# A change to a kernel

A Trainium2 kernel in Tile. Each change is traced through the code before it is run; then its result is given, and at the end why.

## The inputs

From the reference program:

~~~python
D_MODEL = 1024
BATCH = 1
SEQ = 512
DEPTH = 2
GRID_W = 64
CTX_LEN = 256
CONV_DIM = 512
CONV_K = 31
ML_HEADS = 4
ML_HEAD_DIM = 128
ML_DIM = ML_HEADS * ML_HEAD_DIM
ML_CHUNK = 128
MLA_HEADS = 8
QK_NOPE = 64
QK_ROPE = 32
V_HEAD = 64
Q_LORA = 768
KV_LORA = 256
ROPE_THETA = 10000.0
ROPE_FREQ = QK_ROPE // 4
MLA_SCALE = (QK_NOPE + QK_ROPE) ** -0.5
Q_BLOCK = 128
D_FF = 4 * D_MODEL
N_BRANCH = 3
LN_EPS = 1e-5
COLS = (2 * CONV_DIM, 3 * ML_DIM, ML_DIM, 4 * ML_HEADS, Q_LORA, KV_LORA, QK_ROPE, N_BRANCH * D_MODEL)
IN_SPLITS = tuple(int(s) for s in np.cumsum(COLS)[:-1])
N_IN = int(sum(COLS))
OFF_GIF = COLS[0] + COLS[1] + COLS[2]
kernel_name = 'hybrid_conv_mlstm_mla_block'
~~~

The reference program's inputs, by name, type and shape:

~~~text
x: float32 [1, 512, 1024]
c: float32 [1, 1024]
ctx: float32 [1, 256, 1024]
c_ctx: float32 [1024]
w_mod: float32 [2, 1024, 6144]
b_mod: float32 [2, 6144]
w_in: float32 [2, 1024, 7216]
b_in: float32 [2, 7216]
w_dw: float32 [2, 31, 512]
b_dw: float32 [2, 512]
conv_norm_g: float32 [2, 512]
conv_norm_b: float32 [2, 512]
w_conv_out: float32 [2, 512, 1024]
mlstm_norm_g: float32 [2, 512]
w_mlstm_out: float32 [2, 512, 1024]
q_norm_g: float32 [2, 768]
w_uq: float32 [2, 768, 768]
kv_norm_g: float32 [2, 256]
w_ukv: float32 [2, 256, 1024]
w_mla_out: float32 [2, 512, 1024]
w_out: float32 [2, 1024, 1024]
b_out: float32 [2, 1024]
ln1_g: float32 [2, 1024]
ln1_b: float32 [2, 1024]
w1: float32 [2, 1024, 4096]
b1: float32 [2, 4096]
w2: float32 [2, 4096, 1024]
b2: float32 [2, 1024]
ln2_g: float32 [2, 1024]
ln2_b: float32 [2, 1024]
~~~

## The kernel

This version passes the check below. Parts that the changes do not touch are left out, as marked.

~~~python
import math
import numpy as np
import concourse.bass as bass
import concourse.tile as tile
from concourse import mybir
F32 = mybir.dt.float32
F32R = mybir.dt.float32r
AF = mybir.ActivationFunctionType
OP = mybir.AluOpType
AX = mybir.AxisListType
L, D, S, SC = 2, 1024, 512, 256
T = S + SC
NT = T // 128
CD, CK, FF = 512, 31, 4096
MH = 4
AH, NOPE, ROPE, QK = 8, 64, 32, 96
QL, KVL = 768, 256
GRID_W, THETA = 64, 10000.0
EPS = 1e-5
ALPHA = (2 * L) ** 0.25
KSCALE = 128.0 ** -0.5
ASCALE = QK ** -0.5
BIG = 1e30
MT_VAL, MT_GATE, MT_K, MT_Q, MT_O, MT_CQ, MT_CKV, MT_G = 0, 4, 8, 12, 16, 20, 26, 28
N_MT = 52
VG0, VG1 = 272, 288
COLS = [("b_in", N_MT), ("b_mod", 48), ("w_dw", 4 * CK), ("b_dw", 4), ("cn_g", 4), ("cn_b", 4), ("ml_g", 4),
        ("qn_g", 6), ("kvn_g", 2), ("b_out", 8), ("ln1_g", 8), ("ln1_b", 8), ("b1", 32), ("b2", 8),
        ("ln2_g", 8), ("ln2_b", 8)]
OFF, _o = {}, 0
for _n, _w in COLS:
    OFF[_n] = _o
    _o += _w
N_COLS = _o
def build(tc, I, out, dbg=None):
    nc = tc.nc
    V, A, G, PE = nc.vector, nc.scalar, nc.gpsimd, nc.tensor
    from contextlib import ExitStack
    ctx = ExitStack()
    cp = ctx.enter_context(tc.tile_pool(name="const", bufs=1))
    wp = ctx.enter_context(tc.tile_pool(name="w", bufs=3))
    gp = ctx.enter_context(tc.tile_pool(name="gen", bufs=35))
    vp = ctx.enter_context(tc.tile_pool(name="v", bufs=12))
    mp = ctx.enter_context(tc.tile_pool(name="mw", bufs=8))
    sp = ctx.enter_context(tc.tile_pool(name="small", bufs=6))
    pp = ctx.enter_context(tc.tile_pool(name="psum", bufs=1, space=bass.MemoryType.PSUM))
    dp = ctx.enter_context(tc.tile_pool(name="dram", bufs=1, space=bass.MemoryType.DRAM))
    def slot(name, dt=F32):
        return gp.tile([128, T], dt, name=name, tag="s")
    def vtile(name):
        return vp.tile([128, 4, 129], F32, name=name, tag="v")
    def wtile(name):
        return mp.tile([128, 512], F32, name=name, tag="m")
    def pg():
        return pp.tile([128, T], F32, name="pg", tag="g", bufs=2)
    def pt():
        return pp.tile([128, 512], F32, name="pt", tag="t", bufs=4)
    def load(src, n):
        t = wp.tile([128, 1152], F32, name="wr", tag="wr")
        nc.sync.dma_start(t[:, :n], src)
        return t[:, :n]
    def mload(src):
        n = src.shape[1]
        t = mp.tile([128, 512], F32, name="ml", tag="m")
        nc.sync.dma_start(t[:, :n], src)
        return t[:, :n]
    def small(n, name, bufs=6):
        return sp.tile([128, n], F32, name=name, bufs=bufs)
    cst = cp.tile([128, 640], F32, name="cst")
    ident, mask_f, mask_b = cst[:, 0:128], cst[:, 128:256], cst[:, 256:384]
    sel_f, sel_b = cst[:, 384:512], cst[:, 512:640]
    cc = cp.tile([128, 8, 2], F32, name="cc")
    nc.sync.dma_start(cc, I["cvec"])
    rope_t = cp.tile([128, 4, 2, ROPE], F32, name="rope_t")
    cols = [cp.tile([128, N_COLS], F32, name=f"cols{l}") for l in range(L)]
    ones = cp.tile([128, 1], F32, name="ones")
    G.memset(ones, 1.0)
    mhalf = cp.tile([128, 4], F32, name="mhalf")
    G.memset(mhalf, -0.5)
    def col(l, name, i):
        o = OFF[name] + i
        return cols[l][:, o:o + 1]
    def colv(l, name, n):
        return cols[l][:, OFF[name]:OFF[name] + n]
    def late_loads():
        nc.sync.dma_start(cols[1], I["cols"][1])
        nc.sync.dma_start(rope_t, I["rope"])
    sil = cp.tile([128, 8, 32], F32, name="sil")
    G.memset(sil, 0.0)
    ct = small(16, "ct", 1)
    A.activation(ct, cc.rearrange("p a b -> p (a b)"), AF.Tanh, scale=0.5)
    ch = small(16, "ch", 1)
    V.tensor_scalar(ch, cc.rearrange("p a b -> p (a b)"), 0.5, None, op0=OP.mult)
    V.scalar_tensor_tensor(sil[:, :, 0:2], ct.rearrange("p (a b) -> p a b", b=2), 1.0,
                           ch.rearrange("p (a b) -> p a b", b=2), op0=OP.add, op1=OP.mult)
    MC = [cp.tile([128, 48, 2], F32, name=f"mod{l}") for l in range(L)]
    def mod_pieces(l, r, order=((0, 1, 2, 3),)):
        for gs in order:
            ps = pt()
            for k in range(8):
                for i, g in enumerate(gs):
                    w = wtile("wm")
                    c0 = r * 2048 + g * 512
                    nc.sync.dma_start(w, I["w_mod"][l, k * 128:(k + 1) * 128, c0:c0 + 512])
                    PE.matmul(ps[32 * i:32 * i + 32, :], sil[:, k, :], w, start=(k == 0), stop=(k == 7),
                              tile_position=(0, 32 * i))
                    if i % 2:
                        yield
            ng = len(gs)
            rows = wtile("modrows")
            A.copy(rows[:32 * ng], ps[:32 * ng])
            p2 = pt()
            for t in range(4):
                PE.transpose(p2[:, t * 32 * ng:(t + 1) * 32 * ng], rows[:32 * ng, t * 128:(t + 1) * 128],
                             ident[:32 * ng, :32 * ng])
            o = OFF["b_mod"] + r * 16
            st = gs[1] - gs[0]
            gsl = slice(gs[0], gs[-1] + 1, st)
            V.tensor_tensor(MC[l][:, r * 16:(r + 1) * 16, :].rearrange("p (g t) v -> p g t v", g=4)[:, gsl],
                            p2[:, :128 * ng].rearrange("p (t g j) -> p g t j", t=4, g=ng)[:, :, :, 0:2],
                            cols[l][:, o:o + 16].rearrange("p (g t o) -> p g t o", g=4, o=1)[:, gsl]
                            .to_broadcast([128, ng, 4, 2]), op=OP.add)
    def bc2(ap):
        n = ap.shape[1]
        return ap.rearrange("p (n o) -> p n o", o=1).to_broadcast([128, n, 2])
    def pcol(name):
        return cp.tile([128, 8, 2], F32, name=name)
    def affine(l, name, g, b, sc, sh):
        p, q = pcol(name + "p"), pcol(name + "q")
        V.scalar_tensor_tensor(p, sc, 1.0, bc2(g), op0=OP.add, op1=OP.mult)
        V.scalar_tensor_tensor(q, sc, 1.0, bc2(b), op0=OP.add, op1=OP.mult)
        V.tensor_tensor(q, q, sh, op=OP.add)
        return p, q
    def plan():
        for l in range(L):
            ng = 3 if l < L - 1 else 2
            fm = lambda i, e=V: (("fm", l, i), I["w_in_fm"][l, i], 1024, e)
            k4 = lambda nm, i: ((nm, l, i), I[nm][l, i], 1024, V)
            for j in range(4):
                yield fm(MT_VAL + j)
                yield fm(MT_GATE + j)
            for i, m in enumerate((VG0, VG0, VG1, VG1)):
                yield ("w_vg", l, i), I["w_vg"][l, i, :, :4 * m], 4 * m, V
            for i in range(MT_K, MT_K + 8):
                yield fm(i)
            for i in range(MT_G, MT_G + 24):
                yield fm(i, G)
            for i in range(MT_O, MT_O + 4):
                yield fm(i, G)
            for nm in ("w_co", "w_mo"):
                for i in range(4):
                    yield k4(nm, i)
            for i in (MT_CKV, MT_CKV + 1, *range(MT_CQ, MT_CQ + 6)):
                yield fm(i)
            for i in range(2):
                yield k4("w_ukv", i)
            for i in range(4):
                yield ("w_uq", l, i), I["w_uq"][l, i], 1152, V
            for i in range(4):
                yield k4("w_ao", i)
            for _ in range(ng):
                for i in range(8):
                    yield k4("w_out", i)
            for f in range(8):
                for j in range(4):
                    yield k4("w1", 4 * f + j)
                for _ in range(ng if f == 7 else 1):
                    for i in range(4):
                        yield ("w2", l, f, i), I["w2"][l, f, i], 1024, V
    LOOK = 2
    todo, staged = plan(), []
    def ahead(k):
        while len(staged) < k:
            p = next(todo, None)
            if p is None:
                return
            staged.append((p[0], wload(*p[1:])))
    def wget(*key):
        ahead(1)
        k, w = staged.pop(0)
        assert k == key, (k, key)
        ahead(LOOK)
        return w
    def wload(src, n, eng):
        r = wp.tile([128, 1152], F32, name="wr", tag="wr")
        nc.sync.dma_start(r[:, :n], src)
        h = wp.tile([128, 1152], F32R, name="wh", tag="wh")
        lo = wp.tile([128, 1152], F32R, name="wl", tag="wl")
        A.copy(h[:, :n], r[:, :n])
        eng.tensor_sub(lo[:, :n], r[:, :n], h[:, :n])
        return h, lo
    def mm3(ps, hs, ls, xh, xl, first, last):
        PE.matmul(ps, hs, xh, start=first, stop=False)
        PE.matmul(ps, hs, xl, start=False, stop=False)
        PE.matmul(ps, ls, xh, start=False, stop=last)
    def split(name, src, n):
        h, lo = slot(name + "h", F32R), slot(name + "l", F32R)
        A.copy(h[:, :n], src)
        V.tensor_sub(lo[:, :n], src, h[:, :n])
        return h, lo
    def gemm(w, koff, nk, act, spec):
        ps = pg()
        if isinstance(spec, int):
            spec = [(0, 512, 0), (512, spec, 512)][:1 + (spec > 512)]
        for c0, c1, o in spec:
            for k in range(nk):
                a, b = (koff + k) * 128, (koff + k + 1) * 128
                mm3(ps[:, o:o + c1 - c0], w[0][:, a:b], w[1][:, a:b], act[k][0][:, c0:c1], act[k][1][:, c0:c1],
                    k == 0, k == nk - 1)
        return ps
    def ln_groups(src, nk, groups, emit, base=0):
        for tts in groups:
            ns = []
            for tt in tts:
                c0 = tt * 128 - base
                pss, st = [], small(12, "st")
                for hf in range(nk // 4):
                    ps = pt()
                    for i in range(4):
                        PE.transpose(ps[:, i * 128:(i + 1) * 128], src[hf * 4 + i][:, c0:c0 + 128], ident)
                    V.bn_stats(st[:, hf * 6:(hf + 1) * 6], ps)
                    pss.append(ps)
                mv = small(2, "mv")
                V.bn_aggr(mv, st[:, :6 * (nk // 4)])
                rs = small(2, "rs")
                V.tensor_scalar(rs[:, 0:1], mv[:, 1:2], EPS, None, op0=OP.add)
                G.tensor_tensor(rs[:, 0:1], rs[:, 0:1], mhalf[:, 0:1], op=OP.pow)
                V.scalar_tensor_tensor(rs[:, 1:2], mv[:, 0:1], -1.0, rs[:, 0:1], op0=OP.mult, op1=OP.mult)
                row = []
                for ps in pss:
                    n = wtile("ln")
                    A.activation(n, ps, AF.Identity, bias=rs[:, 1:2], scale=rs[:, 0:1])
                    row.append(n)
                ns.append(row)
            if emit is None:
                yield tts, ns
                continue
            c0, c1 = tts[0] * 128, tts[-1] * 128 + 128
            for k in range(nk):
                ps = pt()
                for i, tt in enumerate(tts):
                    PE.transpose(ps[:, i * 128:(i + 1) * 128],
                                 ns[i][k // 4][:, (k % 4) * 128:(k % 4 + 1) * 128], ident)
                emit(k, c0, c1, ps[:, :c1 - c0])
        return
    def ln_fm(src, nk, groups, emit, base=0):
        for _ in ln_groups(src, nk, groups, emit, base):
            pass
    mods = iter(())
    def pull(k):
        for _ in range(k):
            next(mods, None)
    xs_dram = dp.tile([8, 128, T], F32, name="xs_dram")
    z_dram = dp.tile([3, 8, 128, T], F32, name="z_dram")
    from itertools import chain
    GX, GC = [0, 1, 2, 3], [4, 5]
    one_sc = pcol("one_sc")
    u = []
    xin = []
    for hf in range(2):
        pieces = mod_pieces(0, 0, ((hf, 2 + hf),))
        for _ in range(8):
            next(pieces)
        if not hf:
            nc.sync.dma_start(cst, I["consts"])
            nc.sync.dma_start(cols[0], I["cols"][0])
        next(pieces, None)
        for k in range(4 * hf, 4 * hf + 4):
            t = slot("x0")
            nc.sync.dma_start(t, I["xc"][k])
            xin.append(t)
            if k < 2:
                ahead(k + 1)
        k4 = slice(4 * hf, 4 * hf + 4)
        V.tensor_scalar(one_sc[:, k4], MC[0][:, 8 + 4 * hf:12 + 4 * hf, :], 1.0, None, op0=OP.add)
        for k in range(4 * hf, 4 * hf + 4):
            x0 = xin[k]
            uf = slot("uf")
            for v, (c0, c1) in enumerate(((0, S), (S, T))):
                A.activation(uf[:, c0:c1], x0[:, c0:c1], AF.Identity, bias=MC[0][:, k, v:v + 1],
                             scale=one_sc[:, k, v:v + 1])
            u.append(split("u", uf, T))
    late_loads()
    hbin = []
    for l in range(L):
        t = cp.tile([128, N_MT], F32, name=f"hbin{l}")
        V.tensor_scalar(t, colv(l, "b_in", N_MT), 0.5, None, op0=OP.mult)
        hbin.append(t)
    kb, bg = [], []
    for l in range(L):
        t = cp.tile([128, 4], F32, name=f"kb{l}")
        V.tensor_scalar(t, colv(l, "b_in", N_MT)[:, MT_K:MT_K + 4], KSCALE, None, op0=OP.mult)
        kb.append(t)
        t = cp.tile([128, 8], F32, name=f"bg{l}")
        V.tensor_tensor(t, colv(l, "b_in", N_MT)[:, MT_CQ:MT_CQ + 8], colv(l, "qn_g", 8), op=OP.mult)
        bg.append(t)
    hcn = []
    for l in range(L):
        t = cp.tile([128, 8], F32, name=f"hcn{l}")
        V.tensor_scalar(t, colv(l, "cn_g", 8), 0.5, None, op0=OP.mult)
        hcn.append(t)
    for l in range(L):
        full = l < L - 1
        n = T if full else S
        groups = [GX, GC] if full else [GX]
        qts = sum(groups, [])
        segs = [(0, S), (S, T)] if full else [(0, S)]
        tg_ = [([0, 1], 0, 0, 256), ([2, 3], 0, 256, 512)] + ([(GC, 1, S, T)] if full else [])
        split_spec = [(a, b, a) for _, _, a, b in tg_]
        if l == 0:
            mods = chain(mod_pieces(0, 1), mod_pieces(0, 2))
        B = lambda i: col(l, "b_in", i)
        HB = lambda i: hbin[l][:, i:i + 1]
        resid = I["xc"] if l == 0 else xs_dram
        def win(i, cols_n):
            return gemm(wget("fm", l, i), 0, 8, u, cols_n)
        bvg = cp.tile([128, VG0 + VG1], F32, name=f"bvg{l}", tag="bvg")
        nc.sync.dma_start(bvg, I["b_vg"][l:l + 1, :].to_broadcast([128, VG0 + VG1]))
        hc, ca = [], []
        for j in range(4):
            ps = win(MT_VAL + j, n)
            val = slot("val")
            A.activation(val[:, :n], ps[:, :n], AF.Identity, bias=HB(MT_VAL + j), scale=0.5)
            ps = win(MT_GATE + j, n)
            tg = slot("tg")
            A.activation(tg[:, :n], ps[:, :n], AF.Tanh, bias=HB(MT_GATE + j), scale=0.5)
            h = slot("hc")
            V.scalar_tensor_tensor(h[:, :n], tg[:, :n], 1.0, val[:, :n], op0=OP.add, op1=OP.mult)
            hc.append(h)
            pull(4)
        def conv_taps():
            for j in range(4):
                acc = slot("ca")
                ca.append(acc)
                wd = lambda t: col(l, "w_dw", j * CK + t)
                h = hc[j]
                V.tensor_scalar(acc[:, :n], h[:, :n], wd(15), col(l, "b_dw", j), op0=OP.mult, op1=OP.add)
                for d in [x for i in range(1, 16) for x in (-i, i)]:
                    for s0, s1 in ((0, S), (S, n)):
                        if s1 <= s0:
                            continue
                        a, b = max(s0, s0 - d), min(s1, s1 - d)
                        V.scalar_tensor_tensor(acc[:, a:b], h[:, a + d:b + d], wd(15 + d), acc[:, a:b],
                                               op0=OP.mult, op1=OP.add)
                    yield
        taps = conv_taps()
        def some_taps(k):
            for _ in range(k):
                next(taps, None)
        vt = []
        for tt in range(NT):
            t = vtile("vt")
            G.memset(t[:, :, 128:129], 1.0)
            vt.append(t)
        gt = slot("gt").rearrange("p (t j) -> p t j", t=NT)
        G.memset(gt, 0.0)
        kr = cp.tile([128, NT, ROPE], F32, name=f"kr{l}", tag="kr")
        for hf, w_n in ((0, VG0), (1, VG1)):
            ws = [wget("w_vg", l, hf * 2 + q) for q in range(2)]
            for tt in range(NT):
                ps = pg()
                t0 = tt * 128
                for k in range(8):
                    wh, wl = ws[k // 4]
                    a, b = (k % 4) * w_n, (k % 4 + 1) * w_n
                    uh, ul = u[k]
                    o = ps[:, :w_n]
                    PE.matmul(o, uh[:, t0:t0 + 128], wh[:, a:b], start=(k == 0), stop=False)
                    PE.matmul(o, uh[:, t0:t0 + 128], wl[:, a:b], start=False, stop=False)
                    PE.matmul(o, ul[:, t0:t0 + 128], wh[:, a:b], start=False, stop=(k == 7))
                bo = hf * VG0
                V.tensor_tensor(vt[tt][:, 2 * hf:2 * hf + 2, 0:128], ps[:, 0:256].rearrange("p (h d) -> p h d", h=2),
                                bvg[:, bo:bo + 256].rearrange("p (h d) -> p h d", h=2), op=OP.add)
                if hf == 0:
                    V.tensor_tensor(gt[:, tt, :].rearrange("p (g j) -> p g j", g=4)[:, :, 0:4],
                                    ps[:, 256:272].rearrange("p (g j) -> p g j", g=4),
                                    bvg[:, 256:272].rearrange("p (g j) -> p g j", g=4), op=OP.add)
                else:
                    V.tensor_tensor(kr[:, tt, :], ps[:, 256:288], bvg[:, VG0 + 256:VG0 + 288], op=OP.add)
        R = slot("rows")
        for tts in ([0, 1, 2, 3], [4, 5]):
            ps = pt()
            for i, tt in enumerate(tts):
                PE.transpose(ps[:, i * 128:(i + 1) * 128], gt[:, tt, :], ident)
            c0, c1 = tts[0] * 128, tts[-1] * 128 + 128
            A.copy(R[:, c0:c1], ps[:, :c1 - c0])
        r36 = slice(0, 36)
        li, fr = R[r36], R[64:100]
        lf = slot("lf")[r36]
        ab = slot("ab")[r36]
        A.activation(ab, fr, AF.Abs)
        A.activation(ab, ab, AF.Exp, scale=-1.0)
        ln = slot("lnr")[r36]
        A.activation(ln, ab, AF.Ln, bias=1.0)
        nd = slot("ndr")[r36]
        V.tensor_scalar(nd, ab, 1.0, None, op0=OP.add)
        V.scalar_tensor_tensor(nd, nd, 1.0, ab, op0=OP.subtract, op1=OP.subtract)
        V.tensor_scalar(lf, fr, 0.0, None, op0=OP.min)
        V.tensor_sub(lf, lf, ln)
        V.tensor_tensor(lf, lf, nd, op=OP.add)
        bc = ab
        zero = nd
        V.memset(zero, 0.0)
        for tt in range(NT):
            a, b = tt * 128, tt * 128 + 128
            V.tensor_tensor_scan(bc[0:4, a:b], lf[0:4, a:b], zero[0:4, a:b], 0.0, op0=OP.add, op1=OP.add)
            rv = slice(b - 1, a - 1 if a else None, -1)
            V.tensor_tensor_scan(bc[32:36, rv], lf[32:36, rv], zero[32:36, rv], 0.0, op0=OP.add, op1=OP.add)
        m = ln
        V.memset(m, 0.0)
        V.tensor_tensor_scan(m[0:4, S:T], lf[0:4, S:T], li[0:4, S:T], 0.0, op0=OP.add, op1=OP.max)
        V.tensor_tensor_scan(m[0:4, 0:S], lf[0:4, 0:S], li[0:4, 0:S], m[0:4, T - 1:T], op0=OP.add, op1=OP.max)
        V.tensor_tensor_scan(m[32:36, ::-1], lf[32:36, ::-1], li[32:36, ::-1], 0.0, op0=OP.add, op1=OP.max)
        mprev = small(NT, "mprev", 1)[r36]
        V.memset(mprev, 0.0)
        V.tensor_copy(mprev[0:4, 5:6], m[0:4, 639:640])
        V.tensor_copy(mprev[0:4, 0:1], m[0:4, 767:768])
        V.tensor_copy(mprev[0:4, 1:4], m[0:4, 127:511:128])
        V.tensor_copy(mprev[32:36, 0:5], m[32:36, 128:768:128])
        g_ = li
        V.tensor_sub(g_, li, bc)
        M_ = bc
        V.tensor_sub(M_, m, bc)
        mlast = small(NT, "mlast", 1)[r36]
        V.memset(mlast, 0.0)
        V.tensor_copy(mlast[0:4, :], M_[0:4, 127:768:128])
        V.tensor_copy(mlast[32:36, :], M_[32:36, 0:768:128])
        def chunks(ap):
            return ap.rearrange("p (t j) -> p t j", t=NT)
        def cbc(ap):
            return ap.rearrange("p (t o) -> p t o", o=1).to_broadcast([36, NT, 128])
        A_ = lf
        V.tensor_tensor(chunks(A_), cbc(mprev), chunks(M_), op=OP.subtract)
        A.activation(A_, A_, AF.Exp)
        W_ = zero
        V.tensor_tensor(chunks(W_), chunks(g_), cbc(mlast), op=OP.subtract)
        A.activation(W_, W_, AF.Exp)
        E_ = m
        A.activation(E_, m, AF.Exp, scale=-1.0)
        kinds = {}
        for name, src in (("g", g_), ("M", M_), ("A", A_), ("W", W_), ("E", E_)):
            ps = pt()
            for tt in range(NT):
                PE.transpose(ps[:, tt * 36:(tt + 1) * 36], src[:, tt * 128:(tt + 1) * 128], ident[r36, r36])
            c = cp.tile([128, NT, 2, 4], F32, name=f"col{name}{l}", tag=f"col{name}")
            pv = ps[:, :NT * 36].rearrange("p (t j) -> p t j", t=NT)
            for d in range(2):
                A.copy(c[:, :, d, :], pv[:, :, 32 * d:32 * d + 4])
            kinds[name] = c
        ast = cp.tile([128, 2, NT, 4], F32, name=f"ast{l}", tag="ast")
# ... lines 451 to 468 left out
        cst_ = [cp.tile([128, 4, 129], F32, name=f"cs{l}{d}", tag=f"cs{d}") for d in range(2)]
        order = ([4, 5, 0, 1, 2, 3], [5, 4, 3, 2, 1, 0])
        hacc = {}
        ht = [None] * 4
        def mstep(j, d):
            tt = order[d][j]
            c0, c1 = tt * 128, tt * 128 + 128
            if tt in qts:
                ps = pt()
                for h in range(MH):
                    PE.transpose(ps[:, h * 128:(h + 1) * 128],
                                 kinds["M"][:, tt, d, h:h + 1].to_broadcast([128, 128]), ident)
                dm = wtile("dm")
                msk = (mask_f, mask_b)[d]
                V.tensor_tensor(dm.rearrange("p (h s) -> p h s", h=4), ps.rearrange("p (h s) -> p h s", h=4),
                                msk[:, None, :].to_broadcast([128, 4, 128]), op=OP.add)
                for h in range(MH):
                    A.activation(dm[:, h * 128:(h + 1) * 128], dm[:, h * 128:(h + 1) * 128], AF.Exp,
# ... lines 487 to 490 left out
                P = wtile("P")
                V.tensor_tensor(P, dm, ps, op=OP.mult)
                ndt = mp.tile([128, 4, 129], F32, name="ndt", tag="m")
# ... lines 494 to 502 left out
                for hp in range(2):
# ... lines 504 to 511 left out
                    else:
                        V.tensor_copy(o, pv)
                rd = small(4, "rd")
                V.scalar_tensor_tensor(rd, ndt[:, :, 128], -1.0, ndt[:, :, 128], op0=OP.mult, op1=OP.max)
                V.tensor_tensor(rd, rd, kinds["E"][:, tt, d, :], op=OP.max)
                V.reciprocal(rd, rd)
                rb = rd.rearrange("p (h o) -> p h o", o=1).to_broadcast([128, 4, 128])
                if tt not in hacc:
                    hacc[tt] = vtile("hacc")
                    V.tensor_tensor(hacc[tt][:, :, 0:128], ndt[:, :, 0:128], rb, op=OP.mult)
# ... lines 522 to 525 left out
            if j < NT - 1:
                ps = pt()
                for h in range(MH):
                    PE.transpose(ps[:, h * 128:(h + 1) * 128], kT[h][:, c0:c1], ident)
                kw = wtile("kw")
                V.tensor_tensor(kw.rearrange("p (h d) -> p h d", h=4), ps.rearrange("p (h d) -> p h d", h=4),
                                kinds["W"][:, tt, d, :].rearrange("p (h o) -> p h o", o=1)
                                .to_broadcast([128, 4, 128]), op=OP.mult)
                for hp in range(2):
                    ps = pt()
# ... lines 536 to 546 left out
        def mnorm(tt):
            hv = hacc[tt]
            st = small(24, "mst", 3)
            mv = small(8, "mmv", 3)
            for h in range(MH):
                V.bn_stats(st[:, h * 6:(h + 1) * 6], hv[:, h, 0:128])
                V.bn_aggr(mv[:, 2 * h:2 * h + 2], st[:, h * 6:(h + 1) * 6])
            rs = small(4, "mrs", 3)
            V.tensor_scalar(rs, mv.rearrange("p (h s) -> p h s", s=2)[:, :, 1], EPS, None, op0=OP.add)
            G.tensor_tensor(rs, rs, mhalf, op=OP.pow)
# ... lines 557 to 563 left out
        def gate(b, mt):
            ps = win(MT_G + b * 8 + mt, n)
            t = slot("gt_")
            A.activation(t[:, :n], ps[:, :n], AF.Tanh, bias=HB(MT_G + b * 8 + mt), scale=0.5)
            return t
        sa = []
        def conv_emit(k, c0, c1, ps):
            w_ = c1 - c0
            if c0 == 0:
                sa.append((slot("sah", F32R), slot("sal", F32R)))
            th, y = wtile("th"), wtile("y")
            A.activation(th[:, :w_], ps, AF.Tanh, bias=hcn[l][:, 4 + k:5 + k], scale=hcn[l][:, k:k + 1])
            V.tensor_scalar(y[:, :w_], ps, hcn[l][:, k:k + 1], hcn[l][:, 4 + k:5 + k], op0=OP.mult, op1=OP.add)
            V.scalar_tensor_tensor(y[:, :w_], th[:, :w_], 1.0, y[:, :w_], op0=OP.add, op1=OP.mult)
            A.copy(sa[k][0][:, c0:c1], y[:, :w_])
            V.tensor_sub(sa[k][1][:, c0:c1], y[:, :w_], sa[k][0][:, c0:c1])
        for b in range(3):
            for mt in range(8):
                g = gate(b, mt)
                nc.sync.dma_start(z_dram[b, mt, :, :n], g[:, :n])
                some_taps(6)
                if b * 8 + mt == 20:
# ... lines 586 to 593 left out
        def merge(b, wname, act):
            for mp2 in range(4):
                w = wget(wname, l, mp2)
                for i in range(2):
                    mt = 2 * mp2 + i
                    ps = gemm(w, 4 * i, 4, act, n)
                    for c0, c1 in segs:
                        g = mload(z_dram[b, mt, :, c0:c1])
                        V.scalar_tensor_tensor(g, g, 1.0, ps[:, c0:c1], op0=OP.add, op1=OP.mult)
                        if b:
                            z0 = mload(z_dram[b - 1, mt, :, c0:c1])
                            G.tensor_tensor(g, g, z0, op=OP.add)
                        nc.sync.dma_start(z_dram[b, mt, :, c0:c1], g)
        for h in range(MH):
            t = slot("ht")
            for tts in groups:
                ps = pt()
                for i, tt in enumerate(tts):
                    PE.transpose(ps[:, i * 128:(i + 1) * 128], hnorm[tt][:, h, 0:128], ident)
                c0, c1 = tts[0] * 128, tts[-1] * 128 + 128
                V.scalar_tensor_tensor(t[:, c0:c1], ot[h][:, c0:c1], 1.0, ps[:, :c1 - c0], op0=OP.add, op1=OP.mult)
# ... lines 615 to 618 left out
        def latent(mt0, nt, gname, nn, scale):
# ... lines 620 to 633 left out
            r = cp.tile([128, NT], F32, name=f"r{gname}{l}", tag=f"r{gname}")
# ... lines 635 to 638 left out
            V.tensor_scalar(r[:, :ntt], ps[:, :ntt], scale ** -2 / (128 * nt), EPS * scale ** -2, op0=OP.mult, op1=OP.add)
            G.tensor_tensor(r[:, :ntt], r[:, :ntt], mhalf[:, 0:1].to_broadcast([128, ntt]), op=OP.pow)
            return act, r
        ckv, rkv = latent(MT_CKV, 2, "kvn_g", T, 1.0)
        cq, rq = latent(MT_CQ, 6, "qn_g", n, ASCALE)
        def rope(x, tt, nh):
            y = sp.tile([128, nh * ROPE], F32, name="ropey", bufs=2)
            yv = y.rearrange("p (h a s f) -> p h a s f", h=nh, a=2, s=2)
            c = rope_t[:, tt, 0, :]
            s_ = rope_t[:, tt, 1, :].rearrange("p (a s f) -> p a s f", a=2, s=2)
            for s in range(2):
                for a in range(2):
                    lo = a * 16 + (1 - s) * 8
                    V.tensor_tensor(yv[:, :, a, s, :], x[:, :, lo:lo + 8],
                                    s_[:, a, s, :][:, None, :].to_broadcast([128, nh, 8]), op=OP.mult)
            V.tensor_tensor(x, x, c[:, None, :].to_broadcast([128, nh, ROPE]), op=OP.mult)
            V.tensor_tensor(x, x, y.rearrange("p (h f) -> p h f", h=nh), op=OP.add)
        def head_T(raw, tts, h, name):
            hi, lo = slot(name + "h", F32R), slot(name + "l", F32R)
            for g4 in (tts[0:4], tts[4:6]):
                if not g4:
                    continue
                ps = pt()
                for i, tt in enumerate(g4):
                    PE.transpose(ps[:QK, i * 128:(i + 1) * 128], raw[tt][:, h * QK:(h + 1) * QK], ident)
                c0, c1 = g4[0] * 128, g4[-1] * 128 + 128
                A.copy(hi[:QK, c0:c1], ps[:QK, :c1 - c0])
                V.tensor_sub(lo[:QK, c0:c1], ps[:QK, :c1 - c0], hi[:QK, c0:c1])
            return hi, lo
        kraw, va = [], []
        for tt in range(NT):
# ... lines 670 to 672 left out
            G.tensor_copy(t.rearrange("p (h f) -> p h f", h=AH)[:, :, NOPE:QK],
                          kr[:, tt:tt + 1, :].to_broadcast([128, AH, ROPE]))
            kraw.append(t)
        for hf in range(2):
            w = wget("w_ukv", l, hf)
            for tt in range(NT):
# ... lines 679 to 689 left out
                else:
                    t = vp.tile([128, 512], F32, name="va", tag="v")
# ... lines 692 to 694 left out
        def prep(pr, i, what):
            h = 2 * pr + i
            heads[what, h] = head_T(qraw, qts, h, "qh") if what == "q" else head_T(kraw, list(range(NT)), h, "kh")
# ... lines 698 to 700 left out
        for hf in range(2):
# ... lines 702 to 722 left out
        for pr in range(AH // 2):
            bl = []
            for tts, k0, k1 in [([0, 1], 0, NT), ([2, 3], 0, NT)] + ([([4, 5], 4, NT)] if full else []):
                B_ = Block()
                B_.pr, B_.tts, B_.k0, B_.nk, B_.left, B_.pts, B_.last = pr, tts, k0, k1 - k0, 4, None, False
                bl.append(B_)
            st = [[(B_, i, qi) for i in range(2) for qi in range(2)] for B_ in bl]
            order = st[0] + ([x for p in zip(st[1], st[2]) for x in p] if full else st[1])
            steps += [(pr, x) for x in order]
        def score(x):
            B_, i, qi = x
            qh, kh = heads["q", 2 * B_.pr + i], heads["k", 2 * B_.pr + i]
            tt = B_.tts[qi]
            ps, off = (pg(), 0) if B_.k0 == 0 else (pt(), 512)
            for c0, c1 in (((0, 512), (512, T)) if B_.k0 == 0 else ((512, T),)):
                mm3(ps[:, c0 - off:c1 - off], qh[0][:QK, tt * 128:tt * 128 + 128], qh[1][:QK, tt * 128:tt * 128 + 128],
                    kh[0][:QK, c0:c1], kh[1][:QK, c0:c1], True, True)
            return ps[:, :B_.nk * 128]
        def softmax(x, sv):
            B_, i, qi = x
            if B_.pts is None:
                B_.pts = [[(mp, vp)[h].tile([128, 2, 256], F32, name="PT", tag="mv"[h]) for _ in range(B_.nk // 2)]
                          for h in range(2)]
                B_.rc = small(4, "rc")
            w_ = B_.nk * 128
            mx = small(2, "mx")
            V.reduce_max(mx[:, 0:1], sv, axis=AX.X, negate=True)
            P = slot("Pa")
# ... lines 751 to 753 left out
        def turn(x, P):
            B_, i, qi = x
            for k4 in range(0, B_.nk, 4):
                kk = min(4, B_.nk - k4)
                p2 = pt()
                for y in range(kk):
                    PE.transpose(p2[:, y * 128:(y + 1) * 128], P[:, (k4 + y) * 128:(k4 + y + 1) * 128], ident)
                for y in range(0, kk, 2):
                    dst = B_.pts[i][(k4 + y) // 2][:, :, qi * 128:(qi + 1) * 128]
                    src = p2[:, y * 128:(y + 2) * 128].rearrange("p (k q) -> p k q", k=2)
                    if y == 0:
                        A.copy(dst, src)
                    else:
                        V.tensor_copy(dst, src)
            B_.left -= 1
        def values(B_):
            po = pt()
            for k in range(B_.nk):
                for i in range(2):
                    h = 2 * B_.pr + i
                    PE.matmul(po[64 * i:64 * i + 64, :256], va[B_.k0 + k][:, h * 64:h * 64 + 64],
                              B_.pts[i][k // 2][:, k % 2, :], start=(k == 0), stop=(k == B_.nk - 1),
                              tile_position=(0, 64 * i))
            p3 = pt()
            for y in range(4):
                PE.transpose(p3[:, y * 128:(y + 1) * 128], B_.rc[:, y:y + 1].to_broadcast([128, 128]), ident)
            rb = wtile("rb")
            for i in range(2):
                A.copy(rb[64 * i:64 * i + 64, :256], p3[64 * i:64 * i + 64, i * 256:(i + 1) * 256])
            c0, c1 = B_.tts[0] * 128, B_.tts[-1] * 128 + 128
            V.tensor_tensor(ofs[B_.pr][:, c0:c1], po[:, :256], rb[:, :256], op=OP.mult)
        AHEAD = 2
        per = len(steps) // (AH // 2)
        scores = {}
        for i in range(AHEAD):
            scores[i] = score(steps[i][1])
        due = None
        for i, (pr, x) in enumerate(steps):
            if i % per == 0:
                ofs.append(slot("of"))
            P = softmax(x, scores.pop(i))
            if pr + 1 < AH // 2 and i % per in (1, 2, 3, 4):
                prep(pr + 1, (i % per - 1) // 2, "kq"[(i % per - 1) % 2])
            if i + AHEAD < len(steps):
                scores[i + AHEAD] = score(steps[i + AHEAD][1])
            if due is not None:
                values(due)
                due = None
# ... lines 802 to 806 left out
        oT = [split("o", t[:, :n], n) for t in oT]
        mc = MC[l]
        g1h, gb1 = pcol(f"g1h{l}"), pcol(f"gb1{l}")
        V.tensor_scalar(g1h, mc[:, 16:24, :], 0.5, None, op0=OP.mult)
        V.tensor_tensor(gb1, mc[:, 16:24, :], bc2(colv(l, "b_out", 8)), op=OP.mult)
        up, uq = affine(l, f"u2{l}", colv(l, "ln1_g", 8), colv(l, "ln1_b", 8), mc[:, 32:40, :], mc[:, 24:32, :])
        ag, ab2 = cp.tile([128, 8], F32, name=f"ag{l}"), pcol(f"ab{l}")
# ... lines 814 to 816 left out
        def packed(m):
            ts = [slot("zp", F32R) for _ in range((m + 2) // 3)]
            return [ts[i // 3][:, i % 3 * 256:(i % 3 + 1) * 256] for i in range(m)]
        zg = []
        for _, _, c0, c1 in tg_:
# ... lines 822 to 826 left out
        for mp2 in range(4):
            w = wget("w_ao", l, mp2)
            for i in range(2):
                mt = 2 * mp2 + i
                ps = gemm(w, 4 * i, 4, oT, n)
                for (_, _, c0, c1), zz in zip(tg_, zg):
# ... lines 833 to 835 left out
                    V.tensor_tensor(g, g, z0, op=OP.add)
                    A.copy(zz[mt][0], g)
                    V.tensor_sub(zz[mt][1], g, zz[mt][0])
        parts = [(0, 0, S), (1, S, T)][:len(groups)]
        acc = [None] * 8
        u2 = [None] * 8
        def norm1(k, c0, c1, ps):
            v = 0 if c0 < S else 1
            if c0 == 0:
                acc[k] = slot("acc")
                u2[k] = (slot("u2h", F32R), slot("u2l", F32R))
            uf = slot("uf")
            V.tensor_scalar(uf[:, c0:c1], ps, up[:, k, v:v + 1], uq[:, k, v:v + 1], op0=OP.mult, op1=OP.add)
            A.copy(u2[k][0][:, c0:c1], uf[:, c0:c1])
            G.tensor_sub(u2[k][1][:, c0:c1], uf[:, c0:c1], u2[k][0][:, c0:c1])
            A.activation(acc[k][:, c0:c1], ps, AF.Identity, bias=ab2[:, k, v:v + 1], scale=ag[:, k:k + 1])
        for (tts, v, c0, c1), zz in zip(tg_, zg):
            w_ = c1 - c0
            if w_ == 512:
                ts_ = [vp.tile([128, 512], F32, name="t1", tag="v") for _ in range(8)]
            else:
                tp = [vp.tile([128, 512], F32, name="t1", tag="v") for _ in range(4)]
# ... lines 858 to 864 left out
        if full:
            mods = chain(*[mod_pieces(l + 1, r) for r in range(3)])
        FB, NF = 4, 8
        for f in range(NF):
# ... lines 869 to 889 left out
        if full:
            nmc = MC[l + 1]
            np_, nq_ = affine(l + 1, f"u1{l}", colv(l, "ln2_g", 8), colv(l, "ln2_b", 8), nmc[:, 8:16, :], nmc[:, 0:8, :])
        def last_w2(v, c0, c1):
            for mp2 in range(4):
                w = wget("w2", l, NF - 1, mp2)
                for i in range(2):
                    mt = 2 * mp2 + i
                    ps = gemm(w, 4 * i, 4, hid, [(c0, c1, 0)])
                    V.scalar_tensor_tensor(acc[mt][:, c0:c1], ps[:, :c1 - c0], mc[:, 40 + mt, v:v + 1],
                                           acc[mt][:, c0:c1], op0=OP.mult, op1=OP.add)
        if full:
            u = [None] * 8
            def norm2(k, c0, c1, ps):
                v = 0 if c0 < S else 1
                if c0 == 0:
                    u[k] = (slot("uh", F32R), slot("ul", F32R))
                if v == 0:
                    xn = slot("xn")
                    A.activation(xn[:, c0:c1], ps, AF.Identity, bias=col(l, "ln2_b", k), scale=col(l, "ln2_g", k))
                    nc.sync.dma_start(xs_dram[k, :, c0:c1], xn[:, c0:c1])
                uf = slot("uf")
                V.tensor_scalar(uf[:, c0:c1], ps, np_[:, k, v:v + 1], nq_[:, k, v:v + 1], op0=OP.mult, op1=OP.add)
                A.copy(u[k][0][:, c0:c1], uf[:, c0:c1])
                G.tensor_sub(u[k][1][:, c0:c1], uf[:, c0:c1], u[k][0][:, c0:c1])
            for tts, v, c0, c1 in tg_:
                last_w2(v, c0, c1)
                ln_fm(acc, 8, [tts], norm2)
        else:
            gb = []
            for i in range(2):
                for hf in range(2):
                    t = slot("gb")
                    nc.sync.dma_start(t[:, :512], I["ln2_row"][i:i + 1, hf * 512:(hf + 1) * 512].to_broadcast([128, 512]))
                    gb.append(t)
            for gi, (gtt, v, c0, c1) in enumerate(tg_):
                last_w2(v, c0, c1)
                for tts, ns in ln_groups(acc, 8, [gtt], None):
                    for tt, row in zip(tts, ns):
                        for hf in range(2):
                            o = hf * 512
                            e1 = V if gi and hf == 0 else G
                            e2 = V if gi else G
                            e1.tensor_tensor(row[hf], row[hf], gb[hf][:, :512], op=OP.mult)
                            e2.tensor_tensor(row[hf], row[hf], gb[2 + hf][:, :512], op=OP.add)
                            nc.sync.dma_start(out[tt * 128:(tt + 1) * 128, o:o + 512], row[hf])
    ctx.close()
def _kmaj(w, m):
    k, mm = w.shape
    return np.ascontiguousarray(w.reshape(k // 128, 128, mm // m, m).transpose(2, 1, 0, 3)).reshape(mm // m, 128, -1)
def pack(inp):
# ... lines 941 to 943 left out
    o["cvec"] = np.ascontiguousarray(np.stack([a["c"][0], a["c_ctx"]], -1).reshape(8, 128, 2).transpose(1, 0, 2))
    o["w_mod"] = np.ascontiguousarray(a["w_mod"])
    w = a["w_in"]
    c = np.cumsum([0, 2 * CD, 3 * 512, 512, 16, QL, KVL, ROPE, 3 * D])
# ... lines 948 to 959 left out
    for l in range(L):
        for hf, ii in ((0, i0), (1, i1)):
            ww = w[l][:, ii].reshape(2, 4, 128, len(ii)).transpose(0, 2, 1, 3).reshape(2, 128, -1)
            vg[l, 2 * hf:2 * hf + 2, :, :ww.shape[2]] = ww
    o["w_vg"] = vg
    o["b_vg"] = np.ascontiguousarray(b[:, np.concatenate([i0, i1])])
    src = {"b_in": b[:, fidx], "b_mod": a["b_mod"], "b_dw": a["b_dw"], "cn_g": a["conv_norm_g"],
           "cn_b": a["conv_norm_b"], "ml_g": a["mlstm_norm_g"], "qn_g": a["q_norm_g"], "kvn_g": a["kv_norm_g"],
           "b_out": a["b_out"], "ln1_g": a["ln1_g"], "ln1_b": a["ln1_b"], "b1": a["b1"], "b2": a["b2"],
           "ln2_g": a["ln2_g"], "ln2_b": a["ln2_b"]}
    cols = np.zeros((L, 128, N_COLS), np.float32)
    for name, n in COLS:
        if name == "w_dw":
            v = a["w_dw"].transpose(0, 2, 1).reshape(L, 4, 128, CK).transpose(0, 2, 1, 3).reshape(L, 128, 4 * CK)
        else:
            v = src[name].reshape(L, n, 128).transpose(0, 2, 1)
        cols[:, :, OFF[name]:OFF[name] + n] = v
    o["cols"] = cols
    def k512(name):
        ww = a[name]
        return np.ascontiguousarray(ww.reshape(L, 4, 128, 4, 2, 128).transpose(0, 3, 2, 4, 1, 5)).reshape(L, 4, 128, 1024)
# ... lines 981 to 986 left out
    o["ln2_row"] = np.ascontiguousarray(np.stack([a["ln2_g"][L - 1], a["ln2_b"][L - 1]]))
    o["consts"] = consts()
    o["rope"] = rope_tables()
    return {k: np.ascontiguousarray(v, dtype=np.float32) for k, v in o.items()}
def consts():
    i = np.arange(128)
    r = np.zeros((128, 640), np.float32)
    r[:, 0:128] = np.eye(128)
    r[:, 128:256] = np.where(i[:, None] > i[None, :], BIG, 0)
    r[:, 256:384] = np.where(i[:, None] < i[None, :], BIG, 0)
    r[127, 384:512] = 1
    r[0, 512:640] = 1
    return r
def rope_tables():
    f = np.float32
    rows = S // GRID_W
    rr, cc = np.meshgrid(np.arange(rows, dtype=f), np.arange(GRID_W, dtype=f), indexing="ij")
    inv = (f(THETA) ** (-np.arange(8, dtype=f) / f(8))).astype(f)
    ang = (np.stack([rr.reshape(-1), cc.reshape(-1)], -1)[..., None] * inv).astype(f)
    cos, sin = np.cos(ang), np.sin(ang)
    t = np.zeros((S, 2, 2, 2, 8), f)
    t[:, 0, :, 0], t[:, 0, :, 1] = cos, cos
    t[:, 1, :, 0], t[:, 1, :, 1] = -sin, sin
    return np.ascontiguousarray(t.reshape(4, 128, 2, ROPE).transpose(1, 0, 2, 3))
def kernel(**inputs):
    import concourse.bacc as bacc
    from concourse.bass_utils import run_bass_kernel_spmd
    arrays = pack(inputs)
    nc = bacc.Bacc("TRN2", target_bir_lowering=False, num_devices=1)
    aps = {k: nc.dram_tensor(k, v.shape, F32, kind="ExternalInput").ap() for k, v in arrays.items()}
    out = nc.dram_tensor("out", (S, D), F32, kind="ExternalOutput").ap()
    with tile.TileContext(nc) as tc:
        build(tc, aps, out)
    r = run_bass_kernel_spmd(nc, [arrays], core_ids=[0])
    return r.results[0]["out"].reshape(1, S, D)
~~~

## The check

Each version is built for the chip and then run in the instruction-level simulator with its race detector on. The run must end, and the outputs must be finite and agree with the reference within bounds. A version can fail by a data race, a semaphore race, a deadlock, NaN or inf, wrong values, a read of memory that it has not written, or a refusal by the build. The simulator fills memory that was never written with NaN and refuses most reads of bytes that still belong to an earlier tile. Tile gives a tile its slot at its first write; tiles of one tag take their slots in the order in which the code first writes them, while other ready work may be reordered; a deadlock over slots is found when the kernel is built.

## Change 1, to the kernel above

~~~diff
--- before.py
+++ after.py
@@ -94,32 +94,27 @@
     V.scalar_tensor_tensor(sil[:, :, 0:2], ct.rearrange("p (a b) -> p a b", b=2), 1.0,
                            ch.rearrange("p (a b) -> p a b", b=2), op0=OP.add, op1=OP.mult)
     MC = [cp.tile([128, 48, 2], F32, name=f"mod{l}") for l in range(L)]
-    def mod_pieces(l, r, order=((0, 1, 2, 3),)):
-        for gs in order:
+    def mod_pieces(l, r, chunks=(0, 1, 2, 3)):
+        for g in chunks:
             ps = pt()
             for k in range(8):
-                for i, g in enumerate(gs):
-                    w = wtile("wm")
-                    c0 = r * 2048 + g * 512
-                    nc.sync.dma_start(w, I["w_mod"][l, k * 128:(k + 1) * 128, c0:c0 + 512])
-                    PE.matmul(ps[32 * i:32 * i + 32, :], sil[:, k, :], w, start=(k == 0), stop=(k == 7),
-                              tile_position=(0, 32 * i))
-                    if i % 2:
-                        yield
-            ng = len(gs)
-            rows = wtile("modrows")
-            A.copy(rows[:32 * ng], ps[:32 * ng])
+                w = wtile("wm")
+                c0 = r * 2048 + g * 512
+                nc.sync.dma_start(w, I["w_mod"][l, k * 128:(k + 1) * 128, c0:c0 + 512])
+                for t in range(4):
+                    PE.matmul(ps[32 * t:32 * t + 32, :128], sil[:, k, :], w[:, t * 128:(t + 1) * 128],
+                              start=(k == 0), stop=(k == 7), tile_position=(0, 32 * t))
+                if k % 2:
+                    yield
+            rows = small(128, "modrows", 2)
+            A.copy(rows, ps[:, :128])
             p2 = pt()
-            for t in range(4):
-                PE.transpose(p2[:, t * 32 * ng:(t + 1) * 32 * ng], rows[:32 * ng, t * 128:(t + 1) * 128],
-                             ident[:32 * ng, :32 * ng])
-            o = OFF["b_mod"] + r * 16
-            st = gs[1] - gs[0]
-            gsl = slice(gs[0], gs[-1] + 1, st)
-            V.tensor_tensor(MC[l][:, r * 16:(r + 1) * 16, :].rearrange("p (g t) v -> p g t v", g=4)[:, gsl],
-                            p2[:, :128 * ng].rearrange("p (t g j) -> p g t j", t=4, g=ng)[:, :, :, 0:2],
-                            cols[l][:, o:o + 16].rearrange("p (g t o) -> p g t o", g=4, o=1)[:, gsl]
-                            .to_broadcast([128, ng, 4, 2]), op=OP.add)
+            PE.transpose(p2[:, :128], rows, ident)
+            o = OFF["b_mod"] + r * 16 + 4 * g
+            V.tensor_tensor(MC[l][:, r * 16 + 4 * g:r * 16 + 4 * g + 4, :],
+                            p2[:, :128].rearrange("p (t j) -> p t j", t=4)[:, :, 0:2],
+                            cols[l][:, o:o + 4].rearrange("p (t o) -> p t o", o=1).to_broadcast([128, 4, 2]),
+                            op=OP.add)
     def bc2(ap):
         n = ap.shape[1]
         return ap.rearrange("p (n o) -> p n o", o=1).to_broadcast([128, n, 2])
@@ -258,13 +253,12 @@
     u = []
     xin = []
     for hf in range(2):
-        pieces = mod_pieces(0, 0, ((hf, 2 + hf),))
-        for _ in range(8):
-            next(pieces)
-        if not hf:
-            nc.sync.dma_start(cst, I["consts"])
-            nc.sync.dma_start(cols[0], I["cols"][0])
-        next(pieces, None)
+        pieces = mod_pieces(0, 0, (hf, 2 + hf))
+        for i in range(9):
+            if not hf and i == 4:
+                nc.sync.dma_start(cst, I["consts"])
+                nc.sync.dma_start(cols[0], I["cols"][0])
+            next(pieces, None)
         for k in range(4 * hf, 4 * hf + 4):
             t = slot("x0")
             nc.sync.dma_start(t, I["xc"][k])
~~~

### Trace

1. The hunks, in order.
   - `mod_pieces` takes `chunks` and handles one 512-column chunk `g` per `ps` (tag "t", PSUM). Each weight tile `w` (tag "m") now feeds four matmuls of 128 columns at column tiles 0, 32, 64 and 96. The yield moves to `if k % 2`.
   - `rows` leaves tag "m" for `small(128, "modrows", 2)`, a new tag in pool `sp`. Four transposes become one 128x128 transpose into `p2[:, :128]`.
   - The write to `MC[l]` covers four indices, with bias columns at `OFF["b_mod"] + r * 16 + 4 * g`.
   - The prologue calls `mod_pieces(0, 0, (hf, 2 + hf))`, makes nine `next` calls, and loads `cst` and `cols[0]` before the call with `i == 4`.

2. Matmul shapes. `sil[:, k, :]` is [128, 32] and `w[:, t * 128:(t + 1) * 128]` is [128, 128], so the result is [32, 128], which matches `ps[32 * t:32 * t + 32, :128]`. For t=0 the output starts at partition 0, for t=2 at 64, for t=3 at 96. Each agrees with `tile_position=(0, 32 * t)`, and both operands start at partition 0. One output row is 512 bytes, inside a 2 KiB bank. These operands are legal.

3. Do four open accumulation groups in one bank destroy each other? At k=0 all four have start true, and all use columns 0..127 of the same bank. The Trainium skill's PSUM page states that the first matmul clears bits over the bank times the quadrants written, and that groups in different quadrants of one bank are independent. Group t writes exactly quadrant t. At k=3 each adds in its own quadrant, and at k=7 each stops. No clear reaches a neighbour. The same skill, on row and column tiles, bars only different row tiles from sharing a bank at one time; here the row tile is 0 throughout. The suspicion has nothing left to stand on.

4. Layout through the transpose. `ps[32t + j, c]` holds conditioning vector j at column 128t + c of chunk g. `A.copy(rows, ps[:, :128])` reads 128 partitions, all written, because the 32 columns of `sil` fill each quadrant (columns 2..31 come from the memset to 0). After `PE.transpose(p2[:, :128], rows, ident)`, `p2[c, 32t + j]` is that value. The view `"p (t j) -> p t j", t=4` with `0:2` gives [128, 4, 2]. Its target is `MC[l][:, r * 16 + 4 * g : ... + 4, :]`, also [128, 4, 2].
   - First trip, r=0, g=0: MC 0..3, bias 0..3.
   - Middle trip, r=1, g=2: MC 24..27, bias `OFF["b_mod"]` + 24..27.
   - Last trip, r=2, g=3: MC 44..47, bias +44..47.
   
   The removed view `(g t)` under offset `r*16` put chunk g, piece t at r*16 + 4g + t, the same index. The broadcast bias [128, 4, 1] to [128, 4, 2] fits. Only `p2` of the tensor inputs is in PSUM, so the Vector engine has one PSUM input. Values are unchanged.

5. Is `ident` or `cols[0]` read before its load is traced? A chunk yields at k=1, 3, 5 and 7, so calls i=0..3 stop inside chunk 0 at its fourth yield. Before i=4 the two loads are issued. Call i=4 then runs the copy, the transpose with `ident`, the bias read, and k=0,1 of chunk 2. Calls 5, 6 and 7 reach k=3, 5 and 7, and call 8 finishes chunk 2 and ends the generator; `next(pieces, None)` absorbs the end. For hf=1 the same nine calls finish chunks 1 and 3. The write to `cst` is thus traced ahead of its first reader, and Tile derives the wait.

6. The readers that follow. `one_sc[:, k4]` reads MC 8..11 for hf=0, written by chunk 2, and MC 12..15 for hf=1, written by chunk 3. The activation bias `MC[0][:, k, ...]` uses k 0..3 from chunk 0, then 4..7 from chunk 1. All exist before they are read.

7. Pull counts. Formerly each r gave 8 k times yields at i=1 and i=3, so 16 yields. Now it gives 4 chunks times 4, so 16. The chain for layer 0 keeps 32 yields and the one for layer 1 keeps 48, with each r finishing on the same call as before. Some remaining pulls are in lines left out, but they see the same count. MC is therefore complete at the same trace point for `g1h`, `affine` and the layer 1 reads.

8. Could slots lock? Tag "t" has 4 buffers. Across a yield one `ps` is held, as before. At a chunk boundary the old `ps` is released by the copy to `rows`, `p2` by the tensor_tensor, and the next `ps` is first written afterwards. `ln_groups` holds at most two `pss` plus a working tile beside the held one, which comes to four at most and matches the old hold. Tag "m" now sees two `w` per yield, as before, and no `modrows`. Each `w` is released by its four matmuls, which wait on nothing later. `modrows` has two slots, each released by one transpose. No cycle forms from these lines.

9. SBUF space, since the new tag costs 2 x 512 = 1024 bytes per partition. Rounded to 32 bytes: gen 35 x 3072 = 107520; v 12 x 2080 = 24960; m 8 x 2080 = 16640; w 9 x 4608 = 41472. These make 190592. Printed constants, with `N_COLS` 328, come to about 18048. Printed small tiles other than `ropey` come to 2016. `ropey` is 2 x nh x 128 bytes, 1024 for four heads or 2048 for eight.
   - Before, with nh=4: 190592 + 18048 + 2016 + 1024 = 211680.
   - After: 212704, against about 212,800, leaving about 100 bytes.
   - With nh=8 the total before would be 212704 and after 213728, over the limit.
   
   The query call of `rope` stands in lines left out, as may further small tiles, so nh is not known. The total cannot be settled; it stays an open risk and not a shown fault.

10. Race on `rows`: the Scalar copy, the transpose and the next rewrite of that slot are ordered by Tile through the tile's accesses. The name `chunks` is a parameter and does not touch the later local function `chunks`.

11. Weighing. Indices, quadrants, yield counts and load order all close. The riskiest new access is the read of `ident` at the end of the first chunk, closed by `if not hf and i == 4` ahead of the fifth `next`. What remains is the tight SBUF total, which would show as a build refusal. No printed line establishes it, so a pass is the forecast.

Verdict before the run: it passes the check (chance of passing: 80 in 100).

### Result

The version passed the check.

## Why change 1 passed

A near version read memory that it had not written, or went out of bounds:

~~~text
RuntimeError: Attempt to read data for sbuf tensor cst_78 (id: 6) accessed memory that's uninitialized
~~~

From that version to this one:

~~~diff
--- before.py
+++ after.py
@@ -255,10 +255,9 @@
     for hf in range(2):
         pieces = mod_pieces(0, 0, (hf, 2 + hf))
-        for _ in range(8):
-            next(pieces)
-        if not hf:
-            nc.sync.dma_start(cst, I["consts"])
-            nc.sync.dma_start(cols[0], I["cols"][0])
-        next(pieces, None)
+        for i in range(9):
+            if not hf and i == 4:
+                nc.sync.dma_start(cst, I["consts"])
+                nc.sync.dma_start(cols[0], I["cols"][0])
+            next(pieces, None)
         for k in range(4 * hf, 4 * hf + 4):
             t = slot("x0")
~~~

Each chunk now ends in its own transpose and bias add, and the place most easily broken is the first reader of `cst`. In `mod_pieces(0, 0, (hf, 2 + hf))` a chunk yields at k = 1, 3, 5 and 7. The fifth `next` therefore runs `PE.transpose(p2[:, :128], rows, ident)` and reads `cols[l]`. The line `if not hf and i == 4` issues both loads just before that call, so the writes are traced ahead of the reads and Tile derives the wait.

In the near version `for _ in range(8)` ran first. Its fifth call traced the transpose ahead of `nc.sync.dma_start(cst, I["consts"])`, so no write preceded that read, and the message names `cst_78` as uninitialized. `cols[0]` was misplaced in the same way, though the message does not name it. With the former pair, both chunks shared one set of four transposes, reached only by the ninth call, so loads after eight calls were early enough.

The four accumulation groups in one bank hold by the Trainium skill's PSUM page: a first matmul clears the bank times the quadrants it writes, and group t writes only quadrant t. The output indices are the old ones: chunk g fills `r * 16 + 4 * g` to +3.

On a chip. No chip run of this version is shown, and a pass in the simulator leaves that open.

The trace in hindsight. Step 5 decided it: it counted four yields per chunk and put the two loads before the fifth call, exactly where the near version failed. Step 3 closed the bank sharing and step 4 the indices. Step 9 left the space open because the query call of `rope` is left out. Its sums recount: 190592 + 18048 + 2016 + 1024 = 211680, and 212704 with `modrows`, against about 212,800. The build settles that everything fits, and by that sum a `ropey` of eight heads, 213728, is excluded. Step 7 rested partly on left-out pulls, but 16 yields per r before and after is printed. The pass also settles the slot question of step 8 for the build.

To carry over. When a generator's work is split into smaller pieces that each end in a read of constants, count which `next` first reaches that read and check that the load is issued before that call.
